# A change to a kernel

A Trainium2 kernel in raw Bass. Each change is traced through the code before it is run; then its result is given, and at the end why.

## The inputs

From the reference program:

~~~python
D_MODEL = 1024
BATCH = 1
SEQ = 256
DEPTH = 1
GRID_W = 64
NA_HEADS = 8
NA_HEAD_DIM = 64
NA_ROWS = 8
NA_COLS = 16
SWA_Q_HEADS = 8
SWA_KV_HEADS = 2
SWA_HEAD_DIM = 64
SWA_WINDOW = 128
SWA_BLOCK = 128
ROPE_THETA = 10000.0
N_EXPERTS = 32
TOP_K = 4
D_FF_EXPERT = 1024
SWIGLU_LIMIT = 7.0
SWIGLU_ALPHA = 1.702
EXPERT_BLOCK = 256
RMS_EPS = 1e-5
NA_WIDTH = NA_HEADS * NA_HEAD_DIM
SWA_Q_WIDTH = SWA_Q_HEADS * SWA_HEAD_DIM
SWA_KV_WIDTH = SWA_KV_HEADS * SWA_HEAD_DIM
IN_SIZES = (NA_WIDTH, NA_WIDTH, NA_WIDTH, SWA_Q_WIDTH, SWA_KV_WIDTH, SWA_KV_WIDTH, D_MODEL, D_MODEL)
D_IN = sum(IN_SIZES)
IN_SPLITS = tuple(int(v) for v in np.cumsum(IN_SIZES)[:-1])
kernel_name = 'hybrid_natten_swa_moe_encoder'
_drawn_inputs = setup_inputs
def setup_inputs(seed: int = 0) -> dict:
    key = jax.random.key(seed)
    ks = jax.random.split(key, 18)
    f32 = jnp.float32
    def nrm(k, shape, scale):
        return jax.random.normal(k, shape, f32) * scale
    return {
        'x': nrm(ks[0], (BATCH, SEQ, D_MODEL), 1.0),
        'norm1_g': 1.0 + nrm(ks[1], (DEPTH, D_MODEL), 0.02),
        'w_in': nrm(ks[2], (DEPTH, D_MODEL, D_IN), D_MODEL ** -0.5),
        'b_in': nrm(ks[3], (DEPTH, D_IN), 0.02),
        'na_rpb': nrm(ks[4], (DEPTH, NA_HEADS, 2 * NA_ROWS - 1, 2 * NA_COLS - 1), 0.5),
        'swa_sinks': nrm(ks[5], (DEPTH, SWA_Q_HEADS), 1.0),
        'w_up_a': nrm(ks[6], (DEPTH, NA_WIDTH, D_MODEL), NA_WIDTH ** -0.5),
        'w_up_b': nrm(ks[7], (DEPTH, SWA_Q_WIDTH, D_MODEL), SWA_Q_WIDTH ** -0.5),
        'w_out': nrm(ks[8], (DEPTH, D_MODEL, D_MODEL), D_MODEL ** -0.5),
        'norm2_g': 1.0 + nrm(ks[9], (DEPTH, D_MODEL), 0.02),
        'w_router': nrm(ks[10], (DEPTH, D_MODEL, N_EXPERTS), D_MODEL ** -0.5),
        'b_router': nrm(ks[11], (DEPTH, N_EXPERTS), 0.01),
        'w1': nrm(ks[12], (DEPTH, N_EXPERTS, D_MODEL, 2 * D_FF_EXPERT), D_MODEL ** -0.5),
        'b1': nrm(ks[13], (DEPTH, N_EXPERTS, 2 * D_FF_EXPERT), 0.02),
        'w2': nrm(ks[14], (DEPTH, N_EXPERTS, D_FF_EXPERT, D_MODEL), D_FF_EXPERT ** -0.5),
        'b2': nrm(ks[15], (DEPTH, N_EXPERTS, D_MODEL), 0.02),
        'final_g': 1.0 + nrm(ks[16], (D_MODEL,), 0.02),
    }
def setup_inputs(seed=0):
    import zlib
    import numpy as np
    out = dict(_drawn_inputs(seed))
    spreads = {}
    factors = {'swa_sinks': 64.0,
     'b1': 14.988,
     'b2': 17.365,
     'final_g': 23.39,
     'norm1_g': 3.84,
     'norm2_g': 4.646,
     'b_router': 5.13}
    for name, (base, spread) in spreads.items():
        noise = np.random.default_rng([zlib.crc32(name.encode()), seed]).standard_normal(out[name].shape)
        drawn = base * np.exp(spread * noise) if base else spread * noise
        out[name] = __import__('jax').numpy.asarray(drawn.astype(out[name].dtype))
    for name, factor in factors.items():
        out[name] = (out[name] * factor).astype(out[name].dtype)
    return out
~~~

## The kernel

This version passes the check below. Parts that the changes do not touch are left out, as marked.

~~~python
from contextlib import ExitStack
import numpy as np
import concourse.bass as bass
from concourse import mybir
F32 = mybir.dt.float32
BF16 = mybir.dt.bfloat16
I32 = mybir.dt.int32
ALU = mybir.AluOpType
ACT = mybir.ActivationFunctionType
AX = mybir.AxisListType
P = 128
D = 1024
T = 256
MT = T // P
KD = D // P
GRID_W, ROWS, NA_ROWS, NA_COLS = 64, 4, 8, 16
HEADS, DH = 8, 64
NA_W = HEADS * DH
KV_HEADS = 2
# ... lines 20 to 22 left out
LIMIT, ALPHA, EPS = 7.0, 1.702, 1e-5
D_IN = 3 * NA_W + NA_W + 2 * KV_HEADS * DH + 2 * D
SCALE = DH ** -0.5
CW = 256
SLOT_F = 2048
SLOTS = 12
N_IN = D_IN // CW
N_UP = 4
N_OUT = D // CW
PRE = N_IN + N_UP + N_OUT
PAIR_F = 2 * SLOT_F
# ... lines 34 to 51 left out
CONST = {}
_at = 0
for _n, _w in _W_KEPT + _W_ATTN:
    CONST[_n] = slice(_at, _at + _w)
    _at += _w
CONST_W = _at
def shape_constants():
    c = np.zeros((P, CONST_W), np.float32)
    half = DH // 2
    i = np.arange(P)
    c[:, CONST["ident"]] = np.eye(P)
    rot = np.zeros((P, P), np.float32)
    for d in range(P):
        if d % DH < half:
            rot[d + half, d] = -1.0
        else:
            rot[d - half, d] = 1.0
    c[:, CONST["rot"]] = rot
    for g in range(KV_HEADS):
        dup = np.zeros((P, P), np.float32)
        dup[g * DH + i % DH, i] = 1.0
        c[:, CONST["dup"]][:, g * P:(g + 1) * P] = dup
        c[:, CONST["dup_rot"]][:, g * P:(g + 1) * P] = rot @ dup
    inv = (THETA ** (-np.arange(half, dtype=np.float32) / half)).astype(np.float32)
    ang = np.arange(T, dtype=np.float32)[None, :] * inv[i % half][:, None]
    c[:, CONST["cos"]] = np.cos(ang)
    c[:, CONST["sin"]] = np.sin(ang)
    col = i % GRID_W
    first = np.clip(col - NA_COLS // 2, 0, GRID_W - NA_COLS)[:, None]
    key = np.arange(GRID_W)[None, :]
    near = np.where((key >= first) & (key < first + NA_COLS), 0.0, NEG)
    c[:, CONST["na_mask"]] = near
    q = np.arange(MT)[None, :, None] * P + i[:, None, None]
    k = np.arange(T)[None, None, :]
    c[:, CONST["swa_mask"]] = np.where(np.abs(k - q) <= WINDOW, 0.0, NEG).reshape(P, MT * T)
    c[:, CONST["before"]] = i[:, None] < i[None, :]
    c[:, CONST["slot"]] = i[None, :] % CAP
    c[:, CONST["over"]] = np.arange(OVER)[None, :]
    c[:, CONST["expert"]] = i[:, None]
    c[:, CONST["groups"]] = i[:, None] == np.arange(PARTS * E)[None, :] % E
    return c
class Chain:
    def __init__(self, eng, sem):
        self.eng, self.sem, self.base, self.n = eng, sem, 0, 0
    def link(self, ins):
# ... lines 97 to 103 stand in the diff
            return ctx.enter_context(nc.sbuf_tensor(name, shape, dt))
        def sem(name):
            return ctx.enter_context(nc.semaphore(name))
        ring = sb("ring", [P, SLOTS, SLOT_F])
        cst = sb("cst", [P, KEPT_W])
        hT = sb("hT", [P, KD, T])
        h2 = hT[:].rearrange("p k t -> p (k t)").rearrange("p (m d) -> p m d", m=MT)
        held = sb("held", [P, HELD, SLOT_F])
        pairs = ring[:].rearrange("p (s two) n -> p s (two n)", two=2)
        arena = held[:].rearrange("p s n -> p (s n)")
        left, right = [0], [HELD * SLOT_F]
        def attn_buf(n):
            left[0] += n
            return arena[:, left[0] - n:left[0]]
        def late_buf(n):
            right[0] -= n
            return arena[:, right[0]:right[0] + n]
        x = late_buf(MT * D).rearrange("p (m d) -> p m d", m=MT)
        g2_b = late_buf(D)
# ... lines 123 to 129 stand in the diff
        cut = lambda a, n: work[:, a:a + n]
        qaT = cut(0, 1024).rearrange("p (b t) -> p b t", t=T)
        kaT = cut(1024, 1024).rearrange("p (b t) -> p b t", t=T)
        oT = cut(2048, 2048).rearrange("p (b t) -> p b t", t=T)
# ... lines 134 to 145 left out
        kraw = sb("kraw", [P, T])
        rtmp = sb("rtmp", [P, 2, T])
        rtmp2 = attn_buf(2 * T).rearrange("p (g t) -> p g t", t=T)
        v_sb = attn_buf(MT * (NA_W + P)).rearrange("p (m n) -> p m n", m=MT)
        v_bias = attn_buf(NA_W + P)
        tables = sb("tables", [P, HEADS * DR * GRID_W])
        na_bias = tables[:].rearrange("p (h w) -> p h w", h=HEADS)
        b1_raw = tables[0:PARTS * E, 0:2 * FF]
        b1_parts = tables[0:PARTS * E, 2 * FF:3 * FF].bitcast(BF16)
# ... lines 155 to 161 stand in the diff
        gf_b = held[:, 0, 0:D]
        sink_b = sb("sink_b", [P, HEADS])
        br_b = sb("br_b", [P, E])
        ones = sb("ones", [P, P])
        minus_half = sb("minus_half", [P, MT])
        ssq_part = sb("ssq_part", [P, N_OUT, MT])
        ssq = sb("ssq", [P, 3, MT])
        msq = sb("msq", [P, 3, MT])
        rstd = sb("rstd", [P, 3, MT])
# ... lines 171 to 192 left out
        ctrl = sb("ctrl", [1, OVER + 1], I32)
        b1_pick = sb("b1_pick", [PARTS * E, CAP], BF16)
        bank = ctx.enter_context(nc.psum_tensor("bank", [P, 8, 512], F32))
# ... lines 196 to 202 stand in the diff
        attn_small_landed, bias_landed = sem("attn_small_landed"), sem("bias_landed")
        final_g_landed = sem("final_g_landed")
        route_landed, b1_landed, b2_landed = sem("route_landed"), sem("b1_landed"), sem("b2_landed")
        b1_split = sem("b1_split")
        landed = [sem(f"chunk_landed{n}") for n in range(SLOTS)]
        pair_landed = [sem(f"pair_landed{n}") for n in range(PAIRS)]
        chunk_used = sem("chunk_used")
# ... lines 210 to 218 stand in the diff
        prob_ready, probT_done, probT_ready = sem("prob_ready"), sem("probT_done"), sem("probT_ready")
        o_done, o_ready, sig_ready = sem("o_done"), sem("o_ready"), sem("sig_ready")
        merged_ready, x2_ready = sem("merged_ready"), sem("x2_ready")
# ... lines 222 to 233 left out
        def C(name):
            at = CONST[name]
            if at.start < KEPT_W:
                return cst[:, at]
            return attn_cst[:, at.start - KEPT_W:at.stop - KEPT_W]
        def slot_of(chunk):
            return chunk % SLOTS
        def landings(chunk):
            return 16 * (chunk // SLOTS + 1)
        def pair_of(c):
            return (c + 1) % PAIRS
        def used_before(blk, c):
            if isinstance(blk, int) and blk == 0:
                return PRE - SLOTS + 1 + 2 * pair_of(c) + 1 if c < PAIRS - 1 else PRE
            return (blk - 1) * BLK + PRE + c + 1
        BLK = W1_CH + W2_CH
        assert PRE == 2 * SLOTS + 1
# ... lines 251 to 275 stand in the diff
                n -= N_IN
                if n < N_UP:
# ... lines 278 to 284 stand in the diff
                if n == 2:
# ... lines 286 to 295 stand in the diff
                    sp.dma_start(br_b[:], bcast(b_router, 0, E)).then_inc(route_landed, 16)
                if n == PRE - 2:
                    sp.wait_ge(scores_done, UNITS)
                    for part in range(PARTS):
                        sp.dma_start(b1_raw[part * E:(part + 1) * E, :], b1[0]).then_inc(b1_landed, 16)
            def pair_source(e, c, cols=slice(0, PAIR_F)):
                w, at = (w1, c) if c < W1_CH else (w2, c - W1_CH)
                return w[bass.ds(e, 1), at, :, cols].rearrange("e p n -> p (e n)")
            def load_held(first, last):
                for n in range(first, last):
                    sp.dma_start(held[:, n, :], pair_source(E - HELD + n, BLK - 1, slice(SLOT_F, PAIR_F))).then_inc(held_landed, 16)
            def load_expert(e, blk, has_held=False):
                for c in range(BLK):
                    cols = slice(0, SLOT_F if has_held and c == BLK - 1 else PAIR_F)
                    sp.wait_ge(chunk_used, used_before(blk, c))
                    sp.dma_start(pairs[:, pair_of(c), cols], pair_source(e, c, cols)).then_inc(pair_landed[c], 16)
            sp.wait_ge(o_ready, UNITS)
# ... lines 313 to 325 left out
            sp.wait_ge(chunk_used, PRE + (E - HELD + 1) * BLK)
            sp.dma_start(gf_b, bcast(final_g, 0, D)).then_inc(final_g_landed, 16)
# ... lines 328 to 343 left out
        def _(pool):
            pool.memset(ones[:], 1.0).then_inc(ones_set, 1)
            pool.memset(minus_half[:], -0.5).then_inc(pool_step, 1)
            pool.wait_ge(pool_step, 1)
# ... lines 348 to 402 stand in the diff
                            last = pe.matmul(dst[:, 1, m * P:(m + 1) * P], hT[:, k, m * P:(m + 1) * P],
                                             w[:, k, P:2 * P], start=k == 0, stop=k == KD - 1)
                last.then_inc(chunk_used, 1)
            def scores(u):
# ... lines 407 to 409 left out
                if u == 4:
                    pe.wait_ge(rope_ready, 1)
                if u:
                    pe.wait_ge(max_ready, u)
                for qt in range(MT):
                    for i in range(2):
                        rows = slice(DH * i, DH * i + DH)
                        q, k = (qaT, kaT[:, pair, :]) if u < 4 else (qbT[:], kbT[:, pair // 2, :])
                        last = pe.matmul(bank[:, BS + i, qt * T:(qt + 1) * T], q[rows, pair, qt * P:(qt + 1) * P],
# ... lines 419 to 424 stand in the diff
                if u == 4:
                    pe.wait_ge(rope_ready, 1)
                for i in range(2):
                    for kt in range(2):
                        for qt in range(MT):
                            last = pe.transpose(bank[:, BT + i, kt * T + qt * P:kt * T + (qt + 1) * P],
                                                prob[u % 2][:, i, qt, kt * P:(kt + 1) * P], C("ident"))
                last.then_inc(probT_done, 1)
            def attend(u):
# ... lines 434 to 437 left out
                if u:
                    pe.wait_ge(o_ready, u)
# ... lines 440 to 445 left out
            def rotate():
                pe.wait_ge(consts_landed, 16)
                pe.wait_ge(proj_read_dve, GATE_C)
                pe.wait_ge(o_ready, 4)
                for b in range(4):
                    pe.matmul(half_(BT + b // 2)[:, b % 2, :], C("rot"), qbT[:, b, :], start=True, stop=True)
                for g in range(KV_HEADS):
                    pe.matmul(half_(BO)[:, g, :], C("dup")[:, g * P:(g + 1) * P], kraw[:], start=True, stop=True)
                    last = pe.matmul(half_(BK)[:, g, :], C("dup_rot")[:, g * P:(g + 1) * P], kraw[:],
                                     start=True, stop=True)
                last.then_inc(rope_done, 1)
            for c in range(N_IN):
                turned, scored = unit_at(TURN_C, c), unit_at(UNIT_C, c)
                if turned is not None:
# ... lines 460 to 479 stand in the diff
            def router(n):
                pe.wait_ge(x2_ready, n + 1)
                dst = half_(4 + n % 2)
                if n >= 2:
                    pe.wait_ge(x2T_ready, n - 1)
                for j in range(2):
                    for m in range(MT):
                        last = pe.transpose(dst[:, j, m * P:(m + 1) * P], x[:, m, n * CW + j * P:n * CW + (j + 1) * P],
                                            C("ident"))
                last.then_inc(x2T_done, 1)
            def router_product(n):
                pe.wait_ge(x2T_ready, n + 1)
                for k in range(2 * n, 2 * n + 2):
                    last = pe.matmul(bank[0:E, LOG, 0:T], wr[:, k, :], x2T[:, k, :], start=k == 0, stop=k == KD - 1)
# ... lines 494 to 496 left out
            for n in range(N_OUT):
                c = N_IN + N_UP + n
                w = ring[:, slot_of(c), :].rearrange("p (k n) -> p k n", n=CW)
                pe.wait_ge(landed[slot_of(c)], landings(c))
                for m in range(MT):
# ... lines 502 to 508 stand in the diff
                    router(n - 1)
                if n > 1:
                    router_product(n - 2)
# ... lines 512 to 514 left out
            def start_sum(m):
                for a in range(2):
                    last = pe.matmul(bank[:, 2 * m + a, :], C("ident"), x[:, m, a * 512:(a + 1) * 512],
# ... lines 518 to 525 left out
            pe.wait_ge(ones_set, 1)
# ... lines 527 to 593 left out
            def expert_block(b, first=False, half=None):
# ... lines 595 to 597 left out
                for k in range(D // P):
                    if k % 2 == 0:
                        pe.wait_ge(pair_landed[k // 2], b * 16 + 16)
                    at = k % 2 * SLOT_F
# ... lines 602 to 606 left out
                    if k % 2:
                        last.then_inc(chunk_used, 1)
# ... lines 609 to 620 left out
                for f in range(FF // P):
# ... lines 622 to 626 left out
                    at = f % 4 * D
# ... lines 628 to 635 left out
                    if f % 4 == 3:
                        last.then_inc(chunk_used, 1)
# ... lines 638 to 667 left out
            pe.wait_ge(scatT_ready, n_over + (E + 1))
            scatter(closes=True)
        @block.vector
# ... lines 671 to 697 stand in the diff
                if c in (4, 5):
                    col = slice((c - 4) * CW, (c - 3) * CW)
                    bias = v_bias[:, col].rearrange("p (o n) -> p o n", o=1).to_broadcast([P, MT, CW])
                    last = dve.tensor_tensor(v_sb[:, :, col], src, bias, ALU.add)
                elif c == 8:
                    dve.tensor_scalar(kraw[:], src[:, 0, :], vec[:, 2 * c:2 * c + 1], None, ALU.add)
                    bias = v_bias[:, NA_W:].rearrange("p (o n) -> p o n", o=1).to_broadcast([P, MT, P])
                    last = dve.tensor_tensor(v_sb[:, :, NA_W:], src[:, 1, :].rearrange("p (m n) -> p m n", m=MT),
                                             bias, ALU.add)
                else:
                    for a in range(2):
# ... lines 709 to 715 stand in the diff
                            last = dve.tensor_scalar(qbT[:, b - 12, :], src[:, a, :], bias, SCALE, ALU.add, ALU.mult)
                last.then_inc(proj_read_dve, 1)
            def rotary():
                two = lambda n: C(n).rearrange("p (o t) -> p o t", o=1).to_broadcast([P, 2, T])
                dve.wait_ge(rope_done, 1)
                for b in range(2):
                    q = qbT[:, 2 * b:2 * b + 2, :]
                    dve.tensor_tensor(rtmp[:], half_(BT + b), two("sin"), ALU.mult)
                    ch.link(dve.tensor_tensor(q, q, two("cos"), ALU.mult))
# ... lines 725 to 727 left out
                dve.tensor_tensor(kbT, rtmp[:], rtmp2[:], ALU.add).then_inc(rope_ready, 1)
            def softmax_front(u):
# ... lines 730 to 735 left out
                if u < 4:
                    if u == 0:
                        dve.wait_ge(masked_bias, HEADS)
                    for qt in range(MT):
                        bias = na_bias[:, 2 * pair:2 * pair + 2, (2 - 2 * qt) * GRID_W:(2 - 2 * qt + ROWS) * GRID_W]
# ... lines 741 to 750 left out
                dve.tensor_scalar(neg_mx[:], mx[:], -1.0, None, ALU.mult).then_inc(max_ready, 1)
            def softmax_back(u):
# ... lines 753 to 757 left out
                for i in range(2):
                    inv = den[:, i, :].rearrange("p (m o) -> p m o", o=1).to_broadcast([P, MT, T])
                    last = dve.tensor_tensor(s[:, i, :, :], s[:, i, :, :], inv, ALU.mult)
                last.then_inc(prob_ready, 1)
            def read_output(u):
                dve.wait_ge(o_done, u + 1)
                dve.tensor_copy(oT[:, u, :], bank[:, BO, 0:T]).then_inc(o_ready, 1)
            for c in range(N_IN):
                turned, scored = unit_at(TURN_C, c), unit_at(UNIT_C, c)
                if c == 5:
# ... lines 768 to 781 stand in the diff
            ch.link(dve.tensor_tensor(b1_raw, b1_raw, b1_parts, ALU.subtract))
            dve.tensor_copy(b1_parts[mid, :], b1_raw[mid, :])
            ch.link(dve.tensor_copy(b1_parts[low, :], b1_raw[low, :]))
            ch.link(dve.tensor_tensor(b1_raw[low, :], b1_raw[low, :], b1_parts[low, :], ALU.subtract))
            dve.tensor_copy(b1_parts[low, :], b1_raw[low, :]).then_inc(b1_split, 1)
            dve.wait_ge(sig_ready, 1)
            dve.wait_ge(proj_read_act, N_IN - GATE_C)
            for hf in range(2):
# ... lines 790 to 816 stand in the diff
                                                scalar=rstd[:, 1, m:m + 1], in1=br_b[:], op0=ALU.mult, op1=ALU.add)
            ch.link(last)
            for m in range(MT):
                last = dve.max(top8[:, m, :], logit[:, m, :])
            ch.link(last)
            dve.tensor_scalar(neg_top[:], top8[:, :, 0], -1.0, None, ALU.mult).then_inc(top_ready, 1)
            fourth = top8[:, :, TOPK - 1:TOPK].to_broadcast([P, MT, E])
            dve.tensor_tensor(equal[:], logit[:], fourth, ALU.is_equal)
            ch.link(dve.tensor_tensor(above[:], logit[:], fourth, ALU.is_gt))
# ... lines 826 to 832 left out
            dve.tensor_tensor(chosen[:], above[:], equal[:], ALU.add).then_inc(chosen_ready, 1)
            dve.scalar_tensor_tensor(out=h2[:, 0, :], in0=x[:, 0, :], scalar=rstd[:, 1, 0:1], in1=g2_b,
                                     op0=ALU.mult, op1=ALU.mult).then_inc(h2_ready, 1)
# ... lines 836 to 841 left out
            dve.tensor_scalar(place[:, :, 0:E], place[:, :, 0:E], -FAR, None, ALU.add).then_inc(place_ready, 1)
# ... lines 843 to 848 left out
            def make_b1_pick(col):
                dve.tensor_copy(b1_pick[:], is_exp[:, col].to_broadcast([PARTS * E, CAP])).then_inc(b1_pick_ready, 1)
# ... lines 851 to 853 left out
                last = dve.tensor_copy(is_exp[rows, 0:E], C("ident")[rows, rows])
# ... lines 855 to 862 left out
            def count_blocks():
# ... lines 864 to 869 left out
                dve.tensor_tensor(extra[:, 0:1], extra[:, 1:2], extra[:, 3:4], ALU.add).then_inc(extra_ready, 1)
            def list_blocks():
# ... lines 872 to 878 left out
                dve.tensor_tensor(sel_off[:], from_j[:], over[:], ALU.mult).then_inc(tr_ready, 1)
                dve.wait_ge(tr_done, 1)
                dve.tensor_copy(shareT, bank[0:E, BH, 0:T])
                dve.tensor_copy(placeT, bank[0:E, BH, T:2 * T]).then_inc(tr_ready, 1)
# ... lines 883 to 891 left out
            def expert_block(b, first=False):
# ... lines 893 to 905 left out
                dve.wait_ge(chunk_used, b * BLK + PRE + W1_CH)
# ... lines 907 to 911 left out
                dve.tensor_tensor(hid, up_s, sig_s, ALU.mult).then_inc(hid_ready, 1)
# ... lines 913 to 915 left out
                dve.wait_ge(chunk_used, b * BLK + PRE + BLK)
# ... lines 917 to 923 left out
            with dve.If(n_over > 0):
                with dve.Fori(0, OVER_MAX) as j:
                    with dve.If(j < n_over):
                        expert_block(j + E)
                    dve.nop()
# ... lines 929 to 947 stand in the diff
                if u >= 4:
                    act.activation(e_sink[:], e_sink[:], ACT.Exp)
                for i in range(2):
                    for qt in range(MT):
                        last = act.activation(s[:, i, qt, :], s[:, i, qt, :], ACT.Exp,
                                              bias=neg_mx[:, i, qt:qt + 1], accum_out=den[:, i, qt:qt + 1])
                last.then_inc(exp_ready, 1)
            def read_probs(u):
# ... lines 956 to 958 left out
                act.activation(probT[:].rearrange("p i k t -> p (i k t)"),
                               bank[:, BT:BT + 2, :].rearrange("p b n -> p (b n)"), ACT.Identity).then_inc(probT_ready, 1)
            def read_gates(c):
                act.wait_ge(chunk_used, c + 1)
# ... lines 963 to 966 left out
                last.then_inc(proj_read_act, 1)
            for c in range(N_IN + 1):
                turned, scored = unit_at(TURN_C, c), unit_at(UNIT_C, c)
# ... lines 970 to 975 left out
                if c == LAST_PLAIN:
                    act.wait_ge(proj_read_act, c - GATE_C)
                    n = 2 * (c - GATE_C)
                    act.activation(gates[:, 0:n, :], gates[:, 0:n, :], ACT.Sigmoid).then_inc(sig_ready, 1)
            g2 = D_IN // P + KD
            for n in range(N_OUT):
                act.wait_ge(x2_ready, n + 1)
                for m in range(MT):
                    last = act.activation(h2[:, m, n * CW:(n + 1) * CW], x[:, m, n * CW:(n + 1) * CW], ACT.Square,
                                          accum_out=ssq_part[:, n, m:m + 1])
                if n == N_OUT - 1:
                    last.then_inc(ssq_act, 1)
                    break
                act.wait_ge(x2T_done, n + 1)
                for j in range(2):
                    k = 2 * n + j
                    last = act.activation(x2T[:, k, :], half_(4 + n % 2)[:, j, :], ACT.Identity,
                                          scale=vec[:, g2 + k:g2 + k + 1])
# ... lines 994 to 1007 left out
            def place_held(i):
                act.wait_ge(chunk_used, (i + (E - HELD)) * BLK + PRE)
                act.activation(pairs[:, pair_of(BLK - 1), SLOT_F:], held[:, bass.ds(i, 1), :].rearrange("p s n -> p (s n)"),
                               ACT.Identity).then_inc(half_placed, 1)
            def expert_block(b):
                act.wait_ge(gate_ready, b + 1)
                act.activation(sig_s, gate_s, ACT.Sigmoid, scale=ALPHA).then_inc(sigm_ready, 1)
# ... lines 1015 to 1017 left out
                act.activation(scatT, bank[:, BU, 0:T], ACT.Identity).then_inc(scatT_ready, 1)
# ... lines 1019 to 1034 left out
            for m in range(MT):
                act.wait_ge(y_done, m + 1)
                act.activation(h2[:, m, :], bank[:, 2 * m:2 * m + 2, :].rearrange("p b n -> p (b n)"), ACT.Square,
                               accum_out=ssq[:, 2, m:m + 1]).then_inc(ssq_act, 1)
_INS = ["x", "norm1_g", "w_in", "b_in", "na_rpb", "swa_sinks", "w_up_a", "w_up_b", "w_out", "norm2_g",
        "w_router", "b_router", "w1", "b1", "w2", "b2", "final_g"]
def tiles_of(inputs):
    def rows_and_columns(w, n, width):
        return w.reshape(-1, P, n, width).transpose(2, 1, 0, 3).reshape(n, P, SLOT_F)
    def row_groups(w, n):
        return w.reshape(E, n, -1, P, w.shape[-1]).transpose(0, 1, 3, 2, 4).reshape(E, n, P, PAIR_F)
    def bias_rows(rpb):
        r, q, a, k = np.ogrid[0:2, 0:GRID_W, 0:DR, 0:GRID_W]
        off = NA_COLS - 1 + k - q
        row = np.broadcast_to(NA_ROWS - 1 - 2 - r + a, (2, GRID_W, DR, GRID_W))
        seen = np.broadcast_to((off >= 0) & (off < RPB_W), row.shape)
        off = np.broadcast_to(np.clip(off, 0, RPB_W - 1), row.shape)
# ... lines 1052 to 1058 stand in the diff
            "w_out": rows_and_columns(w["w_out"], N_OUT, CW),
            "w1": row_groups(w["w1"], W1_CH), "w2": row_groups(w["w2"], W2_CH)}
def kernel(**inputs):
    import concourse.bacc as bacc
    from concourse.bass_utils import run_bass_kernel_spmd
# ... lines 1064 to 1070 stand in the diff
    build_block(nc, *args, out)
    r = run_bass_kernel_spmd(nc, [arrays], core_ids=[0])
    return r.results[0]["out_0"]
~~~

## The check

Each version is built for the chip and then run in the instruction-level simulator with its race detector on. The run must end, and the outputs must be finite and agree with the reference within bounds. A version can fail by a data race, a semaphore race, a deadlock, NaN or inf, wrong values, a read of memory that it has not written, or a refusal by the build. The simulator fills memory that was never written with NaN and refuses most reads of bytes that still belong to an earlier tile.

## Change 1, to the kernel above

~~~diff
--- before.py
+++ after.py
@@ -97,7 +97,7 @@
         ins.then_inc(self.sem, 1)
         self.n += 1
         self.eng.wait_ge(self.sem, self.base + self.n)
-def build_block(nc, consts, x_in, norm1_g, w_in, b_in, na_rpb, swa_sinks, w_up_a, w_up_b, w_out,
+def build_block(nc, consts, vec_in, xT_in, x_in, norm1_g, w_in, b_in, na_rpb, swa_sinks, w_up_a, w_up_b, w_out,
                 norm2_g, w_router, b_router, w1, b1, w2, b2, final_g, out):
     with ExitStack() as ctx:
         def sb(name, shape, dt=F32):
@@ -123,7 +123,9 @@
         UNTIL_NORM2 = 2
         wr = late_buf(KD * E).rearrange("p (k e) -> p k e", e=E)
         gates = late_buf(2 * KD * T).rearrange("p (k t) -> p k t", t=T)
-        h = gates[:, 0:KD, :].rearrange("p k t -> p (k t)").rearrange("p (m d) -> p m d", m=MT)
+        xT = x.rearrange("p m d -> p (m d)").rearrange("p (k t) -> p k t", t=T)
+        xg1 = gates[:, 0:KD, :]
+        square = hT
         merged = gates[:, 0:KD, :]
         x2T = gates[:, KD:2 * KD, :]
         work = sb("work", [P, 4224])
@@ -155,7 +157,8 @@
         b2_sb = tables[0:E, 0:D]
         prob = [attn_buf(2 * MT * T).rearrange("p (i m t) -> p i m t", m=MT, t=T) for n in range(2)]
         probT = attn_buf(4 * T).rearrange("p (i k t) -> p i k t", k=2, t=T)
-        vec_rows = attn_buf(P)
+        sq_sum = attn_buf(T)
+        diag = attn_buf(T).rearrange("p (m t) -> p m t", m=MT)
         assert left[0] <= right[0] and HELD_EARLY * SLOT_F <= right[0]
         n_vec = D_IN // P + 2 * KD
         vec = sb("vec", [P, n_vec])
@@ -196,7 +199,12 @@
         quarter = lambda b: bank[:, b, :].rearrange("p (a t) -> p a t", t=P)
         half_ = lambda b: bank[:, b, :].rearrange("p (a t) -> p a t", t=T)
         rank_done = sem("rank_done")
-        x_landed = [sem(f"x_landed{m}") for m in range(MT)]
+        xT_landed = [sem(f"xT_landed{n}") for n in range(3)]
+        first_landed = [sem(f"first_chunk_landed{n}") for n in range(2)]
+        x_landed = sem("x_landed")
+        xg1_ready, square_done, sq_sum_ready = sem("xg1_ready"), sem("square_done"), sem("sq_sum_ready")
+        ssq_done, diag_ready, scale_done = sem("ssq_done"), sem("diag_ready"), sem("scale_done")
+        hT_scaled = sem("hT_scaled")
         ident_landed, consts_landed, vec_landed = sem("ident_landed"), sem("consts_landed"), sem("vec_landed")
         kept_consts_landed, held_landed = sem("kept_consts_landed"), sem("held_landed")
         half_placed = sem("half_placed")
@@ -210,9 +218,7 @@
         dve_step = sem("dve_step")
         pool_step = sem("pool_step")
         ones_set, ssq_act = sem("ones_set"), sem("ssq_act")
-        msq_ready, rstd_ready, h_ready = sem("msq_ready"), sem("rstd_ready"), sem("h_ready")
-        hT_done, hT_ready = sem("hT_done"), sem("hT_ready")
-        vec_done, vec_ready = sem("vec_done"), sem("vec_ready")
+        msq_ready, rstd_ready = sem("msq_ready"), sem("rstd_ready")
         proj_read_dve, proj_read_act = sem("proj_read_dve"), sem("proj_read_act")
         masked_bias, rope_done, rope_ready = sem("masked_bias"), sem("rope_done"), sem("rope_ready")
         scores_done, max_ready, exp_ready = sem("scores_done"), sem("max_ready"), sem("exp_ready")
@@ -251,25 +257,28 @@
         assert BLK == PAIRS and N_IN * CW == D_IN
         UNITS = HEADS
         GATE_C = 9
-        ROPE_C = GATE_C
-        UNIT_C = [4, 6, 7, 8, 11, 12, 13, 14]
-        TURN_C = [6, 7, 8, 9, 12, 13, 14, 15]
+        ROPE_C = GATE_C + 1
+        UNIT_C = [5, 6, 7, 8, 12, 13, 14, 15]
+        TURN_C = [6, 7, 8, 9, 13, 14, 15, 16]
         unit_at = lambda table, c: table.index(c) if c in table else None
         LAST_PLAIN = TURN_C[-1]
-        BS, BT, BO, BK = 3, 5, 7, 2
+        BS, BT, BO, BK = 3, 5, 7, 3
+        BF, BQ, BR = 4, 6, 7
+        UPB = [4, 2, 0, 6]
+        OUTB = [2, 3, 0, 1]
+        FIRST = [slice(0, 2), slice(2, 4), slice(4, KD)]
         BG, BU, BX, BH = 4, 5, 6, 7
         def bcast(v, at, n):
             return bass.AP(v.tensor, at, [[0, P], [1, n]])
+        def projected(c, a):
+            return half_(BF)[:, 1, :] if (c, a) == (0, 1) else half_(c % 3)[:, a, :]
         block = ctx.enter_context(nc.Block())
         @block.sync
         def _(sp):
-            for m in range(MT):
-                sp.dma_start(x[:, m, :], x_in[0, m * P:(m + 1) * P, :]).then_inc(x_landed[m], 16)
-            sp.dma_start(C("ident"), consts[:, CONST["ident"]]).then_inc(ident_landed, 16)
-            sp.dma_start(vec_rows[0:D_IN // P, :], b_in.rearrange("l (b p) -> (l b) p", p=P)).then_inc(vec_landed, 16)
-            for i, g in enumerate((norm1_g, norm2_g)):
-                at = D_IN // P + i * KD
-                sp.dma_start(vec_rows[at:at + KD, :], g.rearrange("l (b p) -> (l b) p", p=P)).then_inc(vec_landed, 16)
+            for n, ks in enumerate(FIRST):
+                cols = slice(ks.start * CW, ks.stop * CW)
+                sp.dma_start(xT[:, ks, :], xT_in[:, ks, :]).then_inc(xT_landed[n], 16)
+                sp.dma_start(ring[:, 0, cols], w_in[0][:, cols]).then_inc(first_landed[n] if n < 2 else landed[0], 16)
             def chunk_source(n):
                 if n < N_IN:
                     return w_in[n]
@@ -278,7 +287,7 @@
                     return (w_up_a, w_up_b)[n % 2][n // 2]
                 n -= N_UP
                 return w_out[n]
-            for n in range(PRE):
+            for n in range(1, PRE):
                 if n >= SLOTS:
                     sp.wait_ge(chunk_used, n - SLOTS + 1)
                 sp.dma_start(ring[:, slot_of(n), :], chunk_source(n)).then_inc(landed[slot_of(n)], 16)
@@ -286,10 +295,10 @@
                     sp.dma_start(attn_cst, consts[:, KEPT_W:]).then_inc(consts_landed, 16)
                     sp.dma_start(cst[:, P:], consts[:, P:KEPT_W]).then_inc(kept_consts_landed, 16)
                 if n == 3:
-                    sp.dma_start(v_bias[:, 0:NA_W], bcast(b_in, 2 * NA_W, NA_W)).then_inc(attn_small_landed, 16)
-                    sp.dma_start(v_bias[:, NA_W:], bcast(b_in, 4 * NA_W + P, P)).then_inc(attn_small_landed, 16)
-                    sp.dma_start(sink_b[:], bcast(swa_sinks, 0, HEADS)).then_inc(attn_small_landed, 16)
                     sp.dma_start(tables[:], na_rpb).then_inc(bias_landed, 16)
+                if n == SLOTS:
+                    sp.wait_ge(hT_scaled, KD)
+                    sp.dma_start(x, x_in[0].rearrange("(m p) d -> p m d", p=P)).then_inc(x_landed, 16)
                 if n == 8:
                     sp.dma_start(g2_b, bcast(norm2_g, 0, D)).then_inc(route_landed, 16)
                     sp.dma_start(wr[:], w_router[0].rearrange("(k p) e -> p k e", p=P)).then_inc(route_landed, 16)
@@ -348,55 +357,70 @@
             def power(n, tiles, count):
                 pool.wait_ge(msq_ready, count)
                 pool.tensor_tensor(rstd[:, n, tiles], msq[:, n, tiles], minus_half[:, tiles], ALU.pow).then_inc(rstd_ready, 1)
-            power(0, slice(0, 1), 1)
-            power(0, slice(1, 2), 2)
+            power(0, slice(0, MT), 1)
             pool.wait_ge(bias_landed, 16)
             pool.wait_ge(consts_landed, 16)
             for hd in range(HEADS):
                 v = na_bias[:, hd, :].rearrange("p (a c) -> p a c", c=GRID_W)
                 mask = C("na_mask").rearrange("p (o c) -> p o c", o=1).to_broadcast([P, DR, GRID_W])
                 pool.tensor_tensor(v, v, mask, ALU.add).then_inc(masked_bias, 1)
-            power(1, slice(0, MT), 3)
+            power(1, slice(0, MT), 2)
             pool.wait_ge(route_landed, 48)
-            pool.wait_ge(rstd_ready, 3)
+            pool.wait_ge(rstd_ready, 2)
             pool.tensor_tensor(h2[:, 1, :], x[:, 1, :], g2_b, ALU.mult).then_inc(pool_step, 1)
             pool.wait_ge(pool_step, 2)
             pool.tensor_scalar(h2[:, 1, :], h2[:, 1, :], rstd[:, 1, 1:2], None, ALU.mult).then_inc(h2_ready, 1)
-            power(2, slice(0, 1), 4)
-            power(2, slice(1, 2), 5)
+            power(2, slice(0, 1), 3)
+            power(2, slice(1, 2), 4)
         @block.tensor
         def _(pe):
-            pe.wait_ge(ident_landed, 16)
-            pe.wait_ge(vec_landed, 48)
-            pe.transpose(bank[:, 4, 0:n_vec], vec_rows[0:n_vec, :], C("ident")[0:n_vec, 0:n_vec]).then_inc(vec_done, 1)
-            for m in range(MT):
-                pe.wait_ge(h_ready, m + 1)
-                for a in range(2):
-                    for j in range(4):
-                        k = 4 * a + j
-                        last = pe.transpose(quarter(2 * m + a)[:, j, :], h[:, m, k * P:(k + 1) * P], C("ident"))
-                    last.then_inc(hT_done, 1)
-            pe.wait_ge(hT_ready, 2 * MT)
+            def project_first():
+                w = ring[:, 0, :].rearrange("p (k n) -> p k n", n=CW)
+                for n, ks in enumerate(FIRST):
+                    pe.wait_ge(first_landed[n] if n < 2 else landed[0], 16)
+                    for a in range(2):
+                        for k in range(ks.start, ks.stop):
+                            if a == 0:
+                                pe.wait_ge(xg1_ready, k + 1)
+                            last = pe.matmul(projected(0, a), w[:, k, a * P:(a + 1) * P], xg1[:, k, :],
+                                             start=k == 0, stop=k == KD - 1)
+                last.then_inc(chunk_used, 1)
+            def sum_squares():
+                pe.wait_ge(ones_set, 1)
+                pe.wait_ge(sq_sum_ready, 1)
+                for m in range(MT):
+                    last = pe.matmul(bank[:, BQ, m:m + 1], sq_sum[:, m * P:(m + 1) * P], ones[:, 0:1], start=True, stop=True)
+                last.then_inc(ssq_done, 1)
+            def spread_scale():
+                pe.wait_ge(diag_ready, 1)
+                for m in range(MT):
+                    last = pe.matmul(bank[:, BR, m * P:(m + 1) * P], ones[:], diag[:, m, :], start=True, stop=True)
+                last.then_inc(scale_done, 1)
             def project(c):
                 if c >= 3:
                     if c - 3 < GATE_C:
                         pe.wait_ge(proj_read_dve, c - 2)
                     else:
                         pe.wait_ge(proj_read_act, c - 3 - GATE_C + 1)
-                if c % 3 == BK and c > ROPE_C:
-                    pe.wait_ge(rope_ready, 1)
                 w = ring[:, slot_of(c), :].rearrange("p (k n) -> p k n", n=CW)
                 pe.wait_ge(landed[slot_of(c)], landings(c))
                 dst = half_(c % 3)
+                src = xg1 if c == 1 else hT
                 for a in range(2):
                     for k in range(KD):
                         st = dict(start=k == 0, stop=k == KD - 1)
+                        if c == 2 and a == 0:
+                            pe.wait_ge(hT_scaled, k + 1)
+                        if c == 1 and (a, k) == (0, 4):
+                            sum_squares()
+                        if c == 1 and (a, k) == (1, 4):
+                            spread_scale()
                         if c in (4, 5):
                             last = pe.matmul(dst[:, a, :], hT[:, k, a * P:(a + 1) * P], w[:, k, :], **st)
                         elif c == 8 and a == 1:
                             continue
                         else:
-                            last = pe.matmul(dst[:, a, :], w[:, k, a * P:(a + 1) * P], hT[:, k, :], **st)
+                            last = pe.matmul(dst[:, a, :], w[:, k, a * P:(a + 1) * P], src[:, k, :], **st)
                 if c == 8:
                     for m in range(MT):
                         for k in range(KD):
@@ -419,6 +443,8 @@
                                          k[rows, :], start=True, stop=True)
                 last.then_inc(scores_done, 1)
             def turn_probs(u):
+                if u == 0:
+                    pe.wait_ge(ident_landed, 16)
                 pe.wait_ge(prob_ready, u + 1)
                 if u:
                     pe.wait_ge(probT_ready, u)
@@ -460,20 +486,29 @@
                     turn_probs(turned)
                 if scored is not None:
                     scores(scored)
+                if c:
+                    project(c)
+                else:
+                    project_first()
                 if turned is not None:
                     attend(turned)
-                project(c)
                 if c == ROPE_C:
                     rotate()
-            pe.wait_ge(o_ready, UNITS)
-            pe.wait_ge(proj_read_act, N_IN - GATE_C)
             for n in range(N_UP):
                 c, branch = N_IN + n, n % 2
+                if n == 0:
+                    pe.wait_ge(o_ready, 4)
+                    pe.wait_ge(max_ready, UNITS)
+                if n == 1:
+                    pe.wait_ge(o_ready, UNITS)
+                    pe.wait_ge(proj_read_act, N_IN - 2 - GATE_C)
+                if n == 2:
+                    pe.wait_ge(proj_read_act, N_IN - GATE_C)
                 w = ring[:, slot_of(c), :].rearrange("p (k n) -> p k n", n=512)
                 pe.wait_ge(landed[slot_of(c)], landings(c))
                 for j in range(4):
                     for k in range(4):
-                        last = pe.matmul(half_(2 * n + j // 2)[:, j % 2, :], w[:, k, j * P:(j + 1) * P],
+                        last = pe.matmul(half_(UPB[n] + j // 2)[:, j % 2, :], w[:, k, j * P:(j + 1) * P],
                                          oT[:, 4 * branch + k, :], start=k == 0, stop=k == 3)
                 last.then_inc(chunk_used, 1)
             LOG = 7
@@ -502,7 +537,7 @@
                     for k in range(KD):
                         if k in (0, 4):
                             pe.wait_ge(merged_ready, k // 4 + 1)
-                        last = pe.matmul(half_(n)[:, m, :], merged[:, k, m * P:(m + 1) * P], w[:, k, :],
+                        last = pe.matmul(half_(OUTB[n])[:, m, :], merged[:, k, m * P:(m + 1) * P], w[:, k, :],
                                          start=k == 0, stop=k == KD - 1)
                 last.then_inc(chunk_used, 1)
                 if n:
@@ -671,27 +706,28 @@
         def _(dve):
             ch = Chain(dve, dve_step)
             def norm1():
-                dve.wait_ge(x_landed[0], 16)
-                ch.link(dve.tensor_tensor_reduce(out=h[:, 0, :], in0=x[:, 0, :], in1=x[:, 0, :], scale=1.0, scalar=0.0,
-                                                 op0=ALU.mult, op1=ALU.add, accum_out=ssq[:, 0, 0:1]))
+                dve.wait_ge(vec_landed, 16)
+                for n, ks in enumerate(FIRST):
+                    dve.wait_ge(xT_landed[n], 16)
+                    for k in range(ks.start, ks.stop):
+                        g1 = vec[:, D_IN // P + k:D_IN // P + k + 1]
+                        dve.tensor_scalar(xg1[:, k, :], xT[:, k, :], g1, None, ALU.mult).then_inc(xg1_ready, 1)
+                dve.wait_ge(square_done, 3)
+                dve.tensor_reduce(sq_sum, square[:].rearrange("p k t -> p t k"), AX.X, ALU.add).then_inc(sq_sum_ready, 1)
+                dve.wait_ge(ssq_done, 1)
+                dve.tensor_scalar(msq[:, 0, :], bank[:, BQ, 0:MT], 1.0 / D, EPS, ALU.mult, ALU.add).then_inc(msq_ready, 1)
+                dve.wait_ge(ident_landed, 16)
+                dve.wait_ge(rstd_ready, 1)
                 for m in range(MT):
-                    if m == 1:
-                        dve.wait_ge(ssq_act, 1)
-                    dve.tensor_scalar(msq[:, 0, m:m + 1], ssq[:, 0, m:m + 1], 1.0 / D, EPS,
-                                      ALU.mult, ALU.add).then_inc(msq_ready, 1)
-                    dve.wait_ge(rstd_ready, m + 1)
-                    dve.tensor_scalar(h[:, m, :], x[:, m, :], rstd[:, 0, m:m + 1], None, ALU.mult).then_inc(h_ready, 1)
-            dve.wait_ge(ones_set, 1)
+                    last = dve.tensor_scalar(diag[:, m, :], C("ident"), rstd[:, 0, m:m + 1], None, ALU.mult)
+                last.then_inc(diag_ready, 1)
+                dve.wait_ge(scale_done, 1)
+                dve.wait_ge(xg1_ready, KD)
+                ch.link(dve.tensor_copy(kraw[:], half_(BR)[:, 0, :]))
+                scale = kraw[:].rearrange("p (o t) -> p o t", o=1).to_broadcast([P, 2, T])
+                for k in range(0, KD, 2):
+                    dve.tensor_tensor(hT[:, k:k + 2, :], xg1[:, k:k + 2, :], scale, ALU.mult).then_inc(hT_scaled, 2)
             norm1()
-            dve.wait_ge(vec_done, 1)
-            dve.tensor_copy(vec[:], bank[:, 4, 0:n_vec]).then_inc(vec_ready, 1)
-            dve.wait_ge(vec_ready, 1)
-            for g in range(2 * MT):
-                m, a = g // 2, g % 2
-                dve.wait_ge(hT_done, g + 1)
-                g1 = vec[:, D_IN // P + 4 * a:D_IN // P + 4 * a + 4].rearrange("p (k o) -> p k o", o=1)
-                dve.tensor_tensor(hT[:, 4 * a:4 * a + 4, m * P:(m + 1) * P], quarter(g),
-                                  g1.to_broadcast([P, 4, P]), ALU.mult).then_inc(hT_ready, 1)
             def read_projection(c):
                 dve.wait_ge(chunk_used, c + 1)
                 src = half_(c % 3)
@@ -709,7 +745,8 @@
                         b = 2 * c + a
                         bias = vec[:, b:b + 1]
                         if c < 2:
-                            last = dve.tensor_scalar(qaT[:, b, :], src[:, a, :], bias, SCALE, ALU.add, ALU.mult)
+                            ch.link(dve.tensor_tensor(qaT[:, b, :], projected(c, a), kraw[:], ALU.mult))
+                            last = dve.tensor_scalar(qaT[:, b, :], qaT[:, b, :], bias, SCALE, ALU.add, ALU.mult)
                         elif c < 4:
                             last = dve.tensor_scalar(kaT[:, b - 4, :], src[:, a, :], bias, None, ALU.add)
                         else:
@@ -768,14 +805,15 @@
                     dve.wait_ge(attn_small_landed, 48)
                 if 1 <= c <= GATE_C:
                     read_projection(c - 1)
+                if unit_at(TURN_C, c - 1) is not None:
+                    read_output(unit_at(TURN_C, c - 1))
                 if scored is not None:
                     softmax_front(scored)
-                if turned is not None:
-                    read_output(turned)
                 if scored is not None:
                     softmax_back(scored)
                 if c == ROPE_C:
                     rotary()
+            read_output(UNITS - 1)
             dve.wait_ge(b1_landed, 16 * PARTS)
             mid, low = slice(E, 2 * E), slice(2 * E, 3 * E)
             ch.link(dve.tensor_copy(b1_parts, b1_raw))
@@ -790,27 +828,29 @@
                 ga, gb = gates[:, 4 * hf:4 * hf + 4, :], gates[:, KD + 4 * hf:KD + 4 * hf + 4, :]
                 lifted = lambda b: bank[:, b:b + 2, :].rearrange("p b (a t) -> p (b a) t", t=T)
                 dve.wait_ge(chunk_used, N_IN + 2 * hf + 1)
-                dve.tensor_tensor(ga, ga, lifted(4 * hf), ALU.mult)
+                dve.tensor_tensor(ga, ga, lifted(UPB[2 * hf]), ALU.mult)
                 dve.wait_ge(chunk_used, N_IN + 2 * hf + 2)
-                ch.link(dve.tensor_tensor(gb, gb, lifted(4 * hf + 2), ALU.mult))
+                ch.link(dve.tensor_tensor(gb, gb, lifted(UPB[2 * hf + 1]), ALU.mult))
                 dve.tensor_tensor(ga, ga, gb, ALU.add).then_inc(merged_ready, 1)
             for n in range(N_OUT):
                 xs = x[:, :, n * CW:(n + 1) * CW]
+                if n == 0:
+                    dve.wait_ge(x_landed, 16)
                 dve.wait_ge(chunk_used, N_IN + N_UP + n + 1)
-                dve.tensor_tensor(xs, xs, half_(n), ALU.add).then_inc(x2_ready, 1)
+                dve.tensor_tensor(xs, xs, half_(OUTB[n]), ALU.add).then_inc(x2_ready, 1)
             dve.wait_ge(x2T_done, N_OUT)
             dve.wait_ge(x2T_ready, N_OUT - 1)
             for k in range(KD - 2, KD):
                 g2 = D_IN // P + KD + k
                 last = dve.tensor_scalar(x2T[:, k, :], half_(4 + (N_OUT - 1) % 2)[:, k % 2, :], vec[:, g2:g2 + 1], None, ALU.mult)
             last.then_inc(x2T_ready, 1)
-            dve.wait_ge(ssq_act, 2)
+            dve.wait_ge(ssq_act, 1)
             ch.link(dve.tensor_reduce(ssq[:, 1, :], ssq_part[:].rearrange("p n m -> p m n"), AX.X, ALU.add))
             dve.tensor_scalar(msq[:, 1, :], ssq[:, 1, :], 1.0 / D, EPS, ALU.mult, ALU.add).then_inc(msq_ready, 1)
             dve.wait_ge(route_landed, 48)
             dve.wait_ge(logT_done, 1)
             dve.tensor_copy(logT, bank[0:E, 7, 0:T]).then_inc(logT_ready, 1)
-            dve.wait_ge(rstd_ready, 3)
+            dve.wait_ge(rstd_ready, 2)
             dve.wait_ge(log_done, 1)
             for m in range(MT):
                 last = dve.scalar_tensor_tensor(out=logit[:, m, :], in0=bank[:, 6, m * E:(m + 1) * E],
@@ -929,19 +969,25 @@
                 dve.nop()
             dve.wait_ge(final_g_landed, 16)
             for m in range(MT):
-                dve.wait_ge(ssq_act, 3 + m)
+                dve.wait_ge(ssq_act, 2 + m)
                 dve.tensor_scalar(msq[:, 2, m:m + 1], ssq[:, 2, m:m + 1], 1.0 / D, EPS,
                                   ALU.mult, ALU.add).then_inc(msq_ready, 1)
-                dve.wait_ge(rstd_ready, 4 + m)
+                dve.wait_ge(rstd_ready, 3 + m)
                 for a in range(2):
                     cols = slice(a * 512, (a + 1) * 512)
                     dve.scalar_tensor_tensor(out=h2[:, m, cols], in0=bank[:, 2 * m + a, :], scalar=rstd[:, 2, m:m + 1],
                                              in1=gf_b[:, cols], op0=ALU.mult, op1=ALU.mult).then_inc(out_ready, 1)
         @block.scalar
         def _(act):
-            act.wait_ge(x_landed[1], 16)
-            act.activation(h[:, 1, :], x[:, 1, :], ACT.Square, accum_out=ssq[:, 0, 1:2]).then_inc(ssq_act, 1)
-            act.wait_ge(vec_ready, 1)
+            act.dma_start(vec[:], vec_in).then_inc(vec_landed, 16)
+            act.dma_start(C("ident"), consts[:, CONST["ident"]]).then_inc(ident_landed, 16)
+            act.dma_start(v_bias[:, 0:NA_W], bcast(b_in, 2 * NA_W, NA_W)).then_inc(attn_small_landed, 16)
+            act.dma_start(v_bias[:, NA_W:], bcast(b_in, 4 * NA_W + P, P)).then_inc(attn_small_landed, 16)
+            act.dma_start(sink_b[:], bcast(swa_sinks, 0, HEADS)).then_inc(attn_small_landed, 16)
+            for n, ks in enumerate(FIRST):
+                act.wait_ge(xT_landed[n], 16)
+                act.activation(square[:, ks, :], xT[:, ks, :], ACT.Square).then_inc(square_done, 1)
+            act.wait_ge(vec_landed, 16)
             def exponentials(u):
                 s = prob[u % 2]
                 act.wait_ge(max_ready, u + 1)
@@ -1052,7 +1098,9 @@
         t = np.where(seen[None], rpb[:, row, off], np.float32(0.0))
         return t.reshape(HEADS, P, DR, GRID_W).transpose(1, 0, 2, 3).reshape(P, HEADS * DR * GRID_W)
     w = {n: np.asarray(inputs[n])[0] for n in ("w_in", "w_up_a", "w_up_b", "w_out", "w1", "w2")}
-    return {"na_rpb": bias_rows(np.asarray(inputs["na_rpb"])[0]),
+    vec = np.concatenate([np.asarray(inputs[n])[0] for n in ("b_in", "norm1_g", "norm2_g")])
+    return {"vec": vec.reshape(-1, P).T, "xT": np.asarray(inputs["x"])[0].T.reshape(KD, P, T).transpose(1, 0, 2),
+            "na_rpb": bias_rows(np.asarray(inputs["na_rpb"])[0]),
             "w_in": rows_and_columns(w["w_in"], N_IN, CW),
             "w_up_a": rows_and_columns(w["w_up_a"], N_UP // 2, 512),
             "w_up_b": rows_and_columns(w["w_up_b"], N_UP // 2, 512),
@@ -1064,7 +1112,8 @@
     nc = bacc.Bacc("TRN2", target_bir_lowering=False, num_devices=1, dynamic_dma_scratch_size=1024)
     arrays, args = {}, []
     tiled = tiles_of(inputs)
-    for name, a in [("consts", shape_constants())] + [(n, np.ascontiguousarray(tiled.get(n, inputs[n]))) for n in _INS]:
+    for name, a in [("consts", shape_constants())] + [(n, np.ascontiguousarray(tiled[n] if n in tiled else inputs[n]))
+                                                           for n in ["vec", "xT"] + _INS]:
         arrays[f"in_{name}"] = a
         args.append(nc.dram_tensor(f"in_{name}", a.shape, mybir.dt.from_np(a.dtype), kind="ExternalInput").ap())
     out = nc.dram_tensor("out_0", (1, T, D), F32, kind="ExternalOutput").ap()
~~~

### Trace

1. Hunks in order.
- `build_block` gains `vec_in` and `xT_in`.
- `xT` (8×256 columns) aliases `x`, `xg1` aliases `gates[:, 0:KD]`, and `square` is `hT`.
- `vec_rows` (128 columns) becomes `sq_sum` and `diag` (512 columns).
- Semaphores are swapped.
- `ROPE_C` is 10, `UNIT_C`/`TURN_C` shift, `BK` is 3; `BF, BQ, BR`, `UPB` and `OUTB` are new.
- SP loads xT and chunk 0 in three parts, then x at `n == SLOTS`.
- Pool makes one `power(0)`, and later counts drop by one.
- PE projects chunks 0 and 1 from `xg1` and adds `sum_squares` and `spread_scale`. `attend` follows `project`.
- DVE gets a new `norm1`, scaled q rows, and later `read_output`.
- ACT issues small DMAs and the squares.
- The host builds `vec` and `xT`.

2. Host shapes. `vec` has 4352 + 1024 + 1024 = 6400 values, giving [128, 50]; `n_vec` = 34 + 16 = 50. `xT` is [1024, 256] reshaped to (8, 128, 256) and transposed to [128, 8, 256], matching the `xT` view. The argument list is consts, vec, xT, then `_INS`, the order of the signature.

3. Space. `attn_buf` grows by 384 columns inside the fixed `held`. The assert `left[0] <= right[0]` guards it, but `HELD` and several buffers are in omitted lines, so that total cannot be formed.

4. Chunk 0. Parts 0 and 1 raise `first_landed[0]` and `[1]`; part 2 raises `landed[0]` to 16. `project_first` waits on each in turn. Chunk 12 reuses slot 0 after `chunk_used >= 1` and takes `landed[0]` to 32 = `landings(12)`. The counts agree, and no other increment can meet the first wait.

5. Are two accumulation groups open at once in chunk 0? a=0 goes to bank 0; a=1 goes to `half_(BF)[:, 1, :]`, bank 4. The Trainium skill's PSUM page says a second starting matmul in one bank and quadrant clears the first group's bits. Different banks avoid that. In `project(1)` the open group is in bank 1, while `sum_squares` starts in bank 6 and `spread_scale` in bank 7. Their two column groups are single matmuls, so cleared bits lose nothing.

6. Norm arithmetic. `sq_sum` sums squares over k; the matmul against `ones[:, 0:1]` sums partitions, giving [128, 1] per m. `msq` becomes `rstd` by Pool. `ones.T @ diag` puts rstd of token t in every row. `kraw` copies bank 7 columns 0..255. For c < 2, DVE computes (product·scale + bias)·SCALE, linked between the two operations. Chunk 2 onward uses scaled `hT`. The algebra holds.

7. Norm order. DVE waits `vec_landed` and `xT_landed[n]`, then increments `xg1_ready` to 8. ACT squares raise `square_done` to 3; DVE waits 3 before reducing. PE waits `ones_set` and `sq_sum_ready`, then DVE waits `ssq_done`, Pool waits `msq_ready` 1, and DVE waits `rstd_ready` and `ident_landed`, builds `diag`, and PE spreads. No wait here needs a later PE instruction. `wait_ge(xg1_ready, KD)` covers the DVE's read of its own output, and `ch.link` covers `kraw`.

8. Can `hT` be overwritten while squares are read? DVE passes `ssq_done`, which follows `sq_sum_ready` from the reduce; closed. `hT_scaled` goes 2, 4, 6, 8, and PE waits 1..8. The Trainium skill gives an increment of 1 as the rule for compute semaphores. Nothing printed shows a builder check against 2, and each threshold implies the needed pair of blocks. A small doubt stays.

9. x over xT. The x DMA waits `hT_scaled >= 8`. DVE's own xT reads are behind `xg1_ready` 8, and ACT's are behind `square_done` 3. Both precede the scaling. DVE waits `x_landed` 16 before the first add to `xs`; later readers come through `x2_ready`. At n=12 SP waits on something needing only chunks 0 and 1, so no cycle forms.

10. `xg1` against `gates`: `read_gates(9)` waits `chunk_used` 10. PE has then read chunks 0 and 1, and passed `hT_scaled` 8, so DVE has read `xg1` too.

11. Projection banks. `project(3)` reuses bank 0 after `proj_read_dve` 1, whose DVE instructions read banks 0 and 4. That also frees bank 4 for `scores(0)` at c=5. `kraw` becomes raw k at c=8, behind the `ch.link` waits that cover its scale readers on DVE, and `rotate` waits `proj_read_dve` 9.

12. Units. At c=6 PE runs turn 0, scores 1, project 6, attend 0. At c=7 DVE runs `read_projection(6)`, `read_output(0)`, then front 2. PE's scores(2) needs `max_ready` 2, made at DVE c=6. attend(1) needs `o_ready` 1, made at DVE c=7 after project(6) and attend(0), both earlier on PE. Last: turn 7 is c=16, and `read_output(7)` stands after the loop; eight outputs in all. The ACT body in lines 970 to 975 is omitted; its printed helpers depend only on these earlier steps.

13. Rope. `rotate` at c=10 waits `o_ready` 4, made at DVE c=10 before `rotary`. That DVE position lies past front(3), so bank 3 is free, and bank 7 has been read. Units resume at c=12 behind `rope_ready`. Removing the bank 2 wait is covered because `BK` no longer uses bank 2.

14. Up products. n=0 uses banks 4, 5: `max_ready` 8 ends score reads, and attend(7) consumed `probT`, so the ACT read of bank 5 precedes it. n=1 uses 2, 3: `proj_read_act` 6 means chunks 9..14, and chunk 14 was the last in bank 2. n=2 uses 0, 1 after all 8 gate chunks. n=3 uses 6, 7 after `o_ready` 8. DVE reads `UPB[2*hf]` and `UPB[2*hf + 1]`, the matching banks.

15. Out products. n=0, 1 use banks 2, 3, read in half 0 before `merged_ready` 1. n=2, 3 use 0, 1, after `merged_ready` 2. `router` takes 4, 5, read in half 0. DVE reads `half_(OUTB[n])`.

16. Removed waits and counts. DVE's `ones_set` wait is implied by `ssq_done`. `ssq_act` now runs 1, 2, 3; `msq_ready` and `rstd_ready` run 1 to 4, and every printed wait was lowered to match. `LAST_PLAIN` = 16 waits `proj_read_act` 7 and applies the sigmoid to 14 blocks, leaving chunk 16. `v_bias` and `sink_b` are waited at c=5, before `read_projection(4)`. PE's first use of ident is guarded in `turn_probs(0)`.

17. No printed line yields a fault. The riskiest new access is the x DMA over xT, closed by `sp.wait_ge(hT_scaled, KD)` with `dve.wait_ge(square_done, 3)`. Residual risk lies in the arena assert, the increment of 2 and the omitted ACT ordering. The forecast is a pass.

Verdict before the run: it passes the check (chance of passing: 82 in 100).

### Result

The version passed the check. It also gave the right result on a Trainium2 chip.

## Why change 1 passed

A near version failed with a data race:

~~~text
PsumBankConflict: PSUM bank conflict (core 0): PE WRITE(bank) and the earlier DVE READ(bank) both use PSUM bank 0, partitions 0-31, and nothing orders them: the earlier instruction is DVE instruction #128 and engine PE is only synchronized with DVE instructions through #127.
Prior Instruction I-1801 : DVE TensorTensor wait:S[chunk_used]>=20 out=[dt.float32@held_set+14080:[[20480, 128], [1, 1024]]] in=[dt.float32@held_set+14080:[[20480, 128], [1, 1024]], dt.float32@bank_set:[[4096, 128], [1, 1024]]] op=AluOpType.mult 
[cut]
~~~

From that version to this one:

~~~diff
--- before.py
+++ after.py
@@ -266,4 +266,5 @@
         BF, BQ, BR = 4, 6, 7
         UPB = [4, 2, 0, 6]
+        OUTB = [2, 3, 0, 1]
         FIRST = [slice(0, 2), slice(2, 4), slice(4, KD)]
         BG, BU, BX, BH = 4, 5, 6, 7
@@ -537,5 +538,5 @@
                         if k in (0, 4):
                             pe.wait_ge(merged_ready, k // 4 + 1)
-                        last = pe.matmul(half_(n)[:, m, :], merged[:, k, m * P:(m + 1) * P], w[:, k, :],
+                        last = pe.matmul(half_(OUTB[n])[:, m, :], merged[:, k, m * P:(m + 1) * P], w[:, k, :],
                                          start=k == 0, stop=k == KD - 1)
                 last.then_inc(chunk_used, 1)
@@ -837,5 +838,5 @@
                     dve.wait_ge(x_landed, 16)
                 dve.wait_ge(chunk_used, N_IN + N_UP + n + 1)
-                dve.tensor_tensor(xs, xs, half_(n), ALU.add).then_inc(x2_ready, 1)
+                dve.tensor_tensor(xs, xs, half_(OUTB[n]), ALU.add).then_inc(x2_ready, 1)
             dve.wait_ge(x2T_done, N_OUT)
             dve.wait_ge(x2T_ready, N_OUT - 1)
~~~

The easiest place to break is the bank choice of the output projection. The new `UPB = [4, 2, 0, 6]` puts the half 0 products in banks 4, 5 and 2, 3, and the half 1 products in banks 0, 1 and 6, 7. PE starts out chunk 0 after `merged_ready` 1, which says only that half 0 has been read; it waits for 2 at `k` 4 of that same chunk.

`OUTB = [2, 3, 0, 1]` sends chunks 0 and 1 to banks 2 and 3, already read. Chunks 2 and 3 take banks 0 and 1 only after PE has passed `merged_ready` 2. The same reasoning frees banks 4 and 5 for `router`.

The near version wrote `half_(n)`, so chunk 0 went to bank 0. Its message names a DVE multiply waiting `chunk_used` >= 20, which is 17 + 2 + 1: the half 1 read `lifted(UPB[2])` of banks 0 and 1, instruction #128. PE was ordered only through #127, likely the half 0 add that raises `merged_ready` to 1. Before the change, half 0 sat in banks 0 to 3, so `half_(n)` was safe there.

The deciding rule is in the message: a bank shared by two engines needs an ordering. The Trainium skill's PSUM page says such an overlap is a hardware error. The near version on a chip: not run.

The trace in hindsight. The forecast was right. Step 15 decided it: banks 2 and 3 read before `merged_ready` 1, banks 0 and 1 only after 2. Step 17 named the x DMA over `xT` as the riskiest access; the near version's message points instead at step 15's banks. The pass settles step 3's arena assert and step 8's increment of 2 for this build and run, and the chip gave the right result too. Step 14's claim that `attend(7)` consumed `probT` after the ACT read rests on left-out lines, as does the ACT loop body in step 12.

To carry over. When a change moves PSUM results to other banks, recheck each later writer of those banks against the exact semaphore count it holds, because a count that covered the old half of the reads may not cover the new one.
